# A change to a kernel

A Trainium2 kernel in raw Bass. Each change is traced through the code before it is run; then its result is given, and at the end why.

## The inputs

From the reference program:

~~~python
D_MODEL = 1024
BATCH = 1
SEQ = 256
DEPTH = 2
CONV_CH = D_MODEL // 2
CONV_WIDTH = 31
SB_HEADS = 8
SB_HEAD_DIM = 64
SB_WIDTH = SB_HEADS * SB_HEAD_DIM
Q_BLOCK = 128
EV_IN = 2 * CONV_CH + 3 * SB_WIDTH
EV_OUT_IN = CONV_CH + SB_WIDTH
LRU_WIDTH = D_MODEL
LRU_BLOCKS = 8
LRU_BLOCK_SIZE = LRU_WIDTH // LRU_BLOCKS
LRU_CONV_WIDTH = 4
LRU_C = 8.0
N_GROUPS = 4
EXPERTS_PER_GROUP = 4
N_EXPERTS = N_GROUPS * EXPERTS_PER_GROUP
TOP_K = 2
GROUP_SCORE_K = 2
D_FF_EXPERT = 512
MOE_BLOCK = 128
N_EVEN = (DEPTH + 1) // 2
N_ODD = DEPTH // 2
EPS = 1e-6
HEAD_DIM = 64
D_ATTN = 512
N_ATTN_HEADS = D_ATTN // HEAD_DIM
D_SGU = 512
N_SGU_GROUPS = 4
SGU_GROUP_DIM = D_SGU // N_SGU_GROUPS
CHUNK = 128
D_MIX = D_ATTN + D_SGU
D_IN = 3 * D_ATTN + 2 * D_SGU
D_FF = 2816
DILATED_PATTERNS = ((128, 1), (512, 4), (2048, 16))
ROPE_THETA = 500000.0
ROPE_DIM = HEAD_DIM // 4
NEG_INF = -1e30
_first_inputs = second_inputs
_narrow_inputs = second_inputs
_drawn_inputs = setup_inputs
def setup_inputs(seed=0):
    out = dict(first_inputs(seed))
    for name, value in second_inputs(seed + 1).items():
        if name != "x":
            out[name + "_2"] = value
    return out
def setup_inputs(seed=0):
    import zlib
    import numpy as np
    out = dict(_drawn_inputs(seed))
    spreads = {}
    factors = {'od_rg_b': 8.0, 'od_ig_b': 3.741}
    for name, (base, spread) in spreads.items():
        noise = np.random.default_rng([zlib.crc32(name.encode()), seed]).standard_normal(out[name].shape)
        drawn = base * np.exp(spread * noise) if base else spread * noise
        out[name] = __import__('jax').numpy.asarray(drawn.astype(out[name].dtype))
    for name, factor in factors.items():
        out[name] = (out[name] * factor).astype(out[name].dtype)
    return out
~~~

## The kernel

This version passes the check below. Parts that the changes do not touch are left out, as marked.

~~~python
from contextlib import ExitStack
import numpy as np
import concourse.bass as bass
from concourse import mybir
F32 = mybir.dt.float32
F32R = mybir.dt.float32r
ALU = mybir.AluOpType
ACT = mybir.ActivationFunctionType
X = mybir.AxisListType.X
T = 256
D = 1024
KC = D // 128
# ... lines 13 to 15 left out
CAP = 128
# ... lines 17 to 51 left out
    for th in range(2):
# ... lines 53 to 69 left out
def weight_plan():
    plan = []
    def by_cols(name, idx, rows, c0, n, split=True):
# ... lines 73 to 80 left out
        for half in range(2):
# ... lines 82 to 89 left out
    def square(name, idx, c0=0, n=2):
        for half in range(n):
# ... lines 92 to 108 left out
    def ffn(l, pre):
# ... lines 110 to 126 left out
        for half in (0, 1, 4, 2, 3):
# ... lines 128 to 151 left out
        self.where = {p[0]: i for i, p in enumerate(self.plan)}
# ... lines 153 to 166 left out
    def last(self, name, idx, c0, rows=D, n=512):
# ... lines 168 to 176 left out
class Own:
    def __init__(self, e, sem):
        self.e, self.sem, self.n = e, sem, 0
    def did(self, ins):
        ins.then_inc(self.sem, 1)
        self.n += 1
        return self.n
    def see(self, n=None):
        if n is None:
            n = self.n
        if n > 0:
            self.e.wait_ge(self.sem, n)
# ... lines 189 to 203 left out
def program(nc, A, out):
    ctx = ExitStack()
    with ctx:
        base = [(nc.sbuf_base + 63) // 64 * 64]
        def sb(name, *shape, dt=F32, at=None):
            where = base[0] if at is None else at
# ... lines 210 to 214 left out
        def S(name):
            name = PLACE.get(name, (name,))[0]
            if name not in sems:
                sems[name] = ctx.enter_context(nc.semaphore("s_" + name))
            return sems[name]
        def V(name, n):
            return S(name), PLACE.get(name, (name, 0))[1] + n
        W = Weights()
# ... lines 223 to 225 left out
        C, at = {}, 0
# ... lines 227 to 230 left out
        xres = sb("xres", 2, D)
        hT = [sb(f"hT{i}", KC, T, dt=F32R) for i in "hl"]
# ... lines 233 to 247 left out
        small = sb("small", 512)
# ... lines 249 to 267 left out
        banks = [ctx.enter_context(nc.psum_tensor(f"bank{i}", [128, 512], F32)) for i in range(8)]
        def region(at, *shape):
            n = int(np.prod(shape))
            a = arena[:, at:at + n]
            if len(shape) == 1:
                return a
            names = "abcd"[:len(shape)]
            return a.rearrange(f"p ({' '.join(names)}) -> p {' '.join(names)}", **dict(zip(names, shape)))
# ... lines 276 to 302 left out
        xn = region(12288, 2, D)
# ... lines 304 to 338 left out
        def quarter(th, nh):
            return xres[:, th, nh * 512:(nh + 1) * 512]
        def two(ap):
            return ap.rearrange("p (a n) -> p a n", a=2)
        def x_after(stage):
            out = {}
            for th in range(2):
                for nh in range(2):
                    if stage == "load":
                        out[th, nh] = S("x"), 16
                    elif stage in ("even", "odd"):
                        out[th, nh] = S(stage + "_x"), 2 * nh + th + 1
# ... lines 351 to 357 stand in the diff
        BEFORE = ("load", "even", "moe0", "odd", "moe1", "ffn0", "mix0", "ffn1", "ffn2", "mix1", "ffn3")
        NORM_MOD = (((0, 0), (0, 1)), ((0, 3), (0, 4)), ((1, 0), (1, 1)), ((1, 3), (1, 4)))
        norm_mods = [2 * max(MOD_ORDER.index(m) for m in p) + 2 for p in NORM_MOD]
# ... lines 361 to 364 left out
        FFN_TURN = (0, 2, 3, 5)
        def ffn_ends(f, g):
            l, pre = FFN[f]
# ... lines 368 to 373 stand in the diff
            return 32 * l + 4 * p + 2 * half + i + 1
        def hot_n(l, p):
            return 30 * l + 2 + 4 * p
        def sync_program(e):
# ... lines 378 to 382 left out
            for i, (key, is_split, k, n) in enumerate(plan):
                if i == W.where["mod_w", (0,), 0, 2 * D]:
# ... lines 385 to 391 left out
                if i >= NSLOT:
                    e.wait_ge(S("used"), i - NSLOT + 1)
                t, landed = raws[i % NSLOT], S(f"raw{i % NSLOT}")
                if key[0] == "gates":
                    for h, nm_ in enumerate(("od_rg_w", "od_ig_w")):
# ... lines 397 to 401 left out
                    a = a[ix]
                r0, c0 = key[2:]
                e.dma_start(shape_of(t, k, n), a[r0:r0 + 128 * k, c0:c0 + n].rearrange("(k p) n -> p k n", p=128)
# ... lines 405 to 413 stand in the diff
            return m, raws[i % NSLOT][:, 0:k * n], rounds[m % NHI][:, 0:k * n], rests[i % NSLOT][:, 0:k * n]
        class Ahead:
            def __init__(self):
                self.n = 0
            def to(self, i):
                todo = range(self.n, max(self.n, W.ahead[i]))
                self.n = max(self.n, W.ahead[i])
                return todo
        def act_split(e, ahead, i):
            for j in ahead.to(i):
                if j in W.nth:
                    m, raw, hi, lo = piece(j)
                    e.wait_ge(S(f"raw{j % NSLOT}"), W.landed[j])
                    if m >= NHI:
                        e.wait_ge(S("used"), W.split[m - NHI] + 1)
                    e.activation(hi, raw, ACT.Copy).then_inc(S("hi"), 1)
# ... lines 430 to 438 left out
        def mod_copy(e, q, copy):
            e.wait_ge(S("used"), mod_used(q))
# ... lines 441 to 462 left out
        def pool_program(e):
            def x_rms(k):
                e.wait_ge(S("x_ms"), k + 1)
                e.tensor_tensor(small[:, 6:8], small[:, 4:6], C["minushalf"][:, 0:2], ALU.pow).then_inc(S("x_rstd"), 1)
# ... lines 467 to 482 left out
            def power(at, sem):
                e.tensor_tensor(small[:, at + 2:at + 4], small[:, at:at + 2], C["minushalf"][:, 0:2], ALU.pow).then_inc(sem, 1)
# ... lines 485 to 490 left out
            x_rms(2)
            e.wait_ge(S("norm_T"), 9)
            e.memset(xb[:, :, 0:3], 0.0).then_inc(S("odd_pad"), 1)
            x_rms(3)
            moe(1)
            for l in range(2):
                x_rms(4 + FFN_TURN[2 * l])
                x_rms(5 + 3 * l)
                e.wait_ge(S("sgu_ms"), l + 1)
                power(100, S("sgu_rstd"))
                e.wait_ge(S("on_ms"), 2 * l + 1)
                power(104, S("on_rstd"))
# ... lines 503 to 509 stand in the diff
            def x_rms(k):
                xq = x_after(BEFORE[k])
                if BEFORE[k].startswith("moe"):
                    e.wait_ge(S("moe_out"), 4 * int(BEFORE[k][3]) + 4)
                for nh in range(2):
                    for th in range(2):
                        e.wait_ge(*xq[th, nh])
                        ins = e.activation(xn[:, th, nh * 512:(nh + 1) * 512], quarter(th, nh), ACT.Square,
                                           accum_out=small[:, 2 * th + nh:2 * th + nh + 1])
                ins.then_inc(S("x_sq"), 1)
            def copy(o, i):
                return e.activation(o, i, ACT.Copy)
            def norm_x(j):
                x_rms(j)
                e.wait_ge(S("x_rstd"), j + 1)
                for half in range(2):
                    h5 = slice(512 * half, 512 * half + 512)
                    e.activation(xn[:, 1, h5], xres[:, 1, h5], ACT.Copy, scale=small[:, 7:8]).then_inc(S("norm_xa"), 1)
            def norm_h(j, split):
                scale, shift = norm_scale[j]
                e.wait_ge(S("mod"), norm_mods[j])
                for n in (1, 3):
                    e.wait_ge(S("norm_T"), 4 * j + n + 1)
                    for i, c in enumerate(NORM_PAIRS[n]):
                        e.activation(hf[:, c, :], banks[n][:, i * T:(i + 1) * T], ACT.Identity, scale=scale[:, c:c + 1],
                                     bias=shift[:, c:c + 1]).then_inc(S("norm_ha"), 1)
                    if split:
                        e.wait_ge(S("norm_hv"), 4 * j + n + 1)
                        e.wait_ge(S("norm_ha"), 4 * j + n + 1)
                        h4 = slice(2 * n - 2, 2 * n + 2)
                        e.activation(hT[0][:, h4, :], hf[:, h4, :], ACT.Copy).then_inc(S("norm_hi"), 1)
            def turn(t):
# ... lines 542 to 549 stand in the diff
                e.activation(crow8, crow8, ACT.Silu).then_inc(S("silu"), 1)
                e.dma_start(cst[:, 128:273], A["constants"][:, 128:273]).then_inc(S("cst"), 16)
                e.dma_start(xres[:, :, :], A["x"].rearrange("a (t p) d -> p (a t) d", p=128)).then_inc(S("x"), 16)
                for k, names in enumerate(row_parts):
# ... lines 554 to 561 left out
                for dst, src in ((qkg[:, 0, :], A["ev_q_g"][0, :]), (qkg[:, 1, :], A["ev_k_g"][0, :]), (rb[:, :], A["router_b"])):
                    e.dma_start(dst, src.partition_broadcast(128)).then_inc(S("bc"), 16)
# ... lines 564 to 569 left out
            def even():
                ev = lambda c0: W.last("ev_in_w", (0,), c0)
                out = lambda r, nh: W.where["ev_out_w", (0,), r, nh * 512]
                def projected(c0, dst, b, sem):
                    act_split(e, ahead, ev(c0))
                    e.wait_ge(S("used"), ev(c0) + 1)
                    for th in range(2):
                        e.activation(dst[:, th, :], banks[b + th][:, :], ACT.Copy).then_inc(sem, 1)
# ... lines 578 to 581 left out
                def turned(g, dst, b):
                    for pr in range(2):
                        e.wait_ge(*V("even_qkT", 2 * g + pr + 1))
                        e.activation(dst[:, pr * 2:pr * 2 + 2, :], two(banks[b + pr][:, :]), ACT.Copy).then_inc(S(f"even_qk{g}"), 1)
                act_split(e, ahead, ev(512))
                e.wait_ge(S("used"), ev(512) + 1)
# ... lines 588 to 623 left out
                e.activation(usq, eu, ACT.Square).then_inc(S("even_usq"), 1)
                e.wait_ge(*V("even_var", 1))
                e.activation(sq[:, 0:T], banks[1][:, 0:T], ACT.Sqrt, scale=1.0 / 512, bias=eps).then_inc(S("even_usd"), 1)
# ... lines 627 to 631 left out
                e.activation(catT[0][:, 0:4, :], eu, ACT.Copy).then_inc(S("even_uh"), 1)
# ... lines 633 to 638 left out
            def moe(l):
                e.wait_ge(S("score"), l + 1)
                e.activation(sm(0, 32), banks[0][:, 0:32], ACT.Sigmoid).then_inc(S("gate_score"), 1)
                for i in range(4):
                    th, cs = i // 2, slice(512 * (i % 2), 512 * (i % 2) + 512)
                    e.wait_ge(S("tok_T"), 4 * l + i + 1)
                    e.activation(htok[0][:, th, cs], banks[4 + i][:, :], ACT.Copy).then_inc(S("tok_hi"), 1)
# ... lines 646 to 649 left out
                e.activation(gr[:, :, :, 0], v2(sm(384, 32), 16), ACT.Copy).then_inc(S("gr_hi"), 1)
                def gathered(p, half, bs):
                    for i, b in enumerate(bs):
                        ch = 4 * half + 2 * i
                        e.wait_ge(S("xg"), x_n(l, p, half, i))
                        e.activation(xg[p % 2][0][:, ch:ch + 2, :], two(banks[b][:, :]), ACT.Copy).then_inc(S("xg_hi"), 1)
                def hidden(ex, b):
                    e.wait_ge(S("hid_T"), 16 * l + ex + 1)
                    e.activation(ug[0].rearrange("p f c -> p (f c)"), banks[b][:, 0:4 * CAP], ACT.Copy).then_inc(S("ug_hi"), 1)
                def down(ex):
                    at = W.where["ex_w2", (l, ex), 256, 0]
                    act_split(e, ahead, at)
                    for nh in range(2):
                        if nh == 0:
                            e.wait_ge(S("y_0"), 16 * l + ex + 1)
                        else:
                            e.wait_ge(S("used"), at + 1)
                        e.activation(yg[0][0:CAP, nh * 512:(nh + 1) * 512], banks[2 + nh][0:CAP, :], ACT.Copy,
                                     scale=gg[0:CAP, ex:ex + 1]).then_inc(S("yg_hi"), 1)
                gathered(0, 0, (2, 3))
                gathered(0, 1, (0, 1))
                for ex in range(NE):
# ... lines 672 to 676 left out
                    e.wait_ge(S("used"), w1 + 1)
# ... lines 678 to 715 left out
            def odd():
# ... lines 717 to 720 left out
                e.activation(N8(0), N8(0), ACT.Exp, scale=-1.0).then_inc(S("odd_lam"), 1)
                od = lambda c0: W.last("od_in_w", (0,), c0)
                for half in range(2):
                    at = od(D + half * 512)
                    act_split(e, ahead, at)
                    e.wait_ge(S("used"), at + 1)
# ... lines 727 to 730 left out
                for half in range(2):
                    at = od(half * 512)
                    act_split(e, ahead, at)
                    e.wait_ge(S("used"), at + 1)
# ... lines 735 to 738 left out
                for i in range(2):
                    e.wait_ge(*V("odd_xc", i + 1))
                    e.activation(catT[0][:, 4 * i:4 * i + 4, :], xc[:, 4 * i:4 * i + 4, :], ACT.Copy).then_inc(S("odd_xch"), 1)
                act_split(e, ahead, W.where["gates",])
                for ch in range(8):
                    for n, (dst, bias) in enumerate(((rr, "rgb"), (ii, "igb"))):
# ... lines 745 to 747 left out
                        else:
                            e.wait_ge(S("used"), W.where["gates",] + 1)
# ... lines 750 to 752 left out
                for i, h4 in enumerate(halves):
                    e.wait_ge(*V("odd_la", i + 1))
                    e.activation(tn[:, h4, :], rr[:, h4, :], ACT.Tanh, scale=-1.0).then_inc(S("odd_tanh"), 1)
# ... lines 756 to 761 left out
                for i, h4 in enumerate(halves):
                    e.wait_ge(*V("odd_m2", i + 1))
                    e.activation(tn[:, h4, :], tn[:, h4, :], ACT.Sqrt, scale=2.0).then_inc(S("odd_mult"), 1)
# ... lines 765 to 767 left out
                for i, h4 in enumerate(halves):
                    e.wait_ge(*V(f"odd_y{i}", 1))
                    e.activation(catT[0][:, h4, :], gy[:, h4, :], ACT.Copy).then_inc(S("odd_yh"), 1)
# ... lines 771 to 777 left out
            def ffn(f):
                turn(FFN_TURN[f])
                for g in range(6):
                    gate, up, down = ffn_ends(f, g)
                    act_split(e, ahead, gate)
                    if g == 0:
# ... lines 784 to 793 stand in the diff
                    if g:
                        act_split(e, ahead, ffn_ends(f, g - 1)[2])
# ... lines 796 to 808 stand in the diff
                    e.wait_ge(S("x_rstd"), 6 + 3 * l)
                    for th in range(2):
                        e.activation(dst[:, th, :], banks[b + th][:, :], func, scale=small[:, 6 + th:7 + th]).then_inc(sem, 1)
                def turned(g, dst):
                    for pr in range(2):
                        e.wait_ge(S("mix_qkT"), 4 * l + 2 * g + pr + 1)
                        e.activation(dst[:, pr * 2:pr * 2 + 2, :], two(banks[pr][:, :]), ACT.Copy).then_inc(S("mix_qk"), 1)
                def squares(src, sq_, at, sem):
                    for th in range(2):
                        ins = e.activation(sq_[:, th, :], src[:, th, :], ACT.Square, accum_out=small[:, at + th:at + th + 1])
                    ins.then_inc(sem, 1)
                def half_turned(part, among):
                    col = c2[("attn", "sgu")[part]]
                    for cc in range(4):
                        e.wait_ge(S("cat_T"), 8 * l + 4 * (1 - part) + cc + 1)
                        e.activation(catT[0][:, 4 * part + cc, :], banks[among[cc % 2]][:, 0:T], ACT.Copy,
                                     scale=col[:, l * 4 + cc:l * 4 + cc + 1]).then_inc(S("cat_hi"), 1)
# ... lines 826 to 853 left out
                def turn_p(n):
                    e.wait_ge(S("mix_PT"), 8 * l + n + 1)
                    e.activation(PT[:, n % 4, :], banks[6 + n % 2][:, :], ACT.Copy).then_inc(S("mix_P"), 1)
# ... lines 857 to 859 left out
                e.activation(wsT, banks[4][:, :].rearrange("p (g t) -> p g t", g=4), ACT.Copy).then_inc(S("sgu_w"), 1)
# ... lines 861 to 877 left out
                for nh in range(2):
                    act_split(e, ahead, W.where["w_out_2", (l,), 0, nh * 512])
# ... lines 880 to 885 left out
            moe(1)
            for l in range(2):
                ffn(2 * l)
# ... lines 889 to 895 stand in the diff
            def split_to(i):
                dve_split(e, ahead, i)
            def tt(o, a, b, op):
                return e.tensor_tensor(o, a, b, op)
            def ts(o, a, s1, s2, op0, op1=None):
                if s2 is None:
                    return e.tensor_scalar(o, a, s1, None, op0)
                return e.tensor_scalar(o, a, s1, s2, op0, op1)
            def stt(o, a, s, b, op0, op1):
                return e.scalar_tensor_tensor(out=o, in0=a, scalar=s, in1=b, op0=op0, op1=op1)
            def mean_square(at, n, of):
                return ts(small[:, at:at + n], small[:, at:at + n], 1.0 / of, EPS, ALU.mult, ALU.add)
            def x_rms(k):
                e.wait_ge(S("x_sq"), k + 1)
                own.did(e.tensor_reduce(small[:, 4:6], v2(small[:, 0:4], 2), X, ALU.add))
                own.see()
                mean_square(4, 2, D).then_inc(S("x_ms"), 1)
            def norm_x(j):
                x_rms(j)
                e.wait_ge(S("x_rstd"), j + 1)
                for half in range(2):
                    h5 = slice(512 * half, 512 * half + 512)
                    ts(xn[:, 0, h5], xres[:, 0, h5], small[:, 6:7], None, ALU.mult).then_inc(S("norm_xv"), 1)
            def norm_h(j, split):
                scale, shift = norm_scale[j]
                e.wait_ge(S("mod"), norm_mods[j])
                for n in (0, 2):
                    e.wait_ge(S("norm_T"), 4 * j + n + 1)
                    for i, c in enumerate(NORM_PAIRS[n]):
                        ts(hf[:, c, :], banks[n][:, i * T:(i + 1) * T], scale[:, c:c + 1], shift[:, c:c + 1], ALU.mult, ALU.add
                           ).then_inc(S("norm_hv"), 1)
                    if split:
                        h4 = slice(2 * n, 2 * n + 4)
                        e.wait_ge(S("norm_hi"), 2 * (j // 2) + n // 2 + 1)
                        tt(hT[1][:, h4, :], hf[:, h4, :], hT[0][:, h4, :].bitcast(F32), ALU.subtract).then_inc(S("norm_lo"), 1)
# ... lines 931 to 940 stand in the diff
                    split_to(at)
                    e.wait_ge(S("used"), at + 1)
                    e.wait_ge(S("mod"), mods)
                    for th in range(2):
                        tmp = acc[:, th, nh * 512:(nh + 1) * 512]
                        own.did(tt(tmp, banks[4 + 2 * nh + th][:, :], gate[:, nh * 512:(nh + 1) * 512], ALU.mult))
                        own.see()
                        tt(quarter(th, nh), quarter(th, nh), tmp, ALU.add).then_inc(S(stage + "_x"), 1)
# ... lines 949 to 964 left out
            def even():
# ... lines 966 to 991 left out
                def head_squares(g):
# ... lines 993 to 995 left out
                    e.tensor_reduce(ss[g], sv, X, ALU.add).then_inc(S(f"even_ss{g}"), 1)
# ... lines 997 to 1024 left out
                for par in range(2):
                    e.wait_ge(*V("even_ln", par + 1))
                    for i in range(3 * par, 3 * par + 3):
# ... lines 1028 to 1030 left out
                        tt(d, d, bc(C["below"], d.shape[1]), ALU.mult).then_inc(S("even_L"), 1)
                mod_vector(e, own, 7)
                conv(2)
                for n, i in enumerate((2, 0, 1, 5, 3, 4)):
                    d = diag(L[:, i, :], i % 3)
                    e.wait_ge(*V("even_R", 3 * (n // 3) + 3))
                    tt(d, diag(banks[i][:, :], i % 3), bc(C["negdiag"], d.shape[1]), ALU.add).then_inc(S("even_d"), 1)
# ... lines 1038 to 1055 left out
                stt(eu, bc(banks[0][:, 0:T], 4), -1.0 / 512, eu, ALU.mult, ALU.add).then_inc(S("even_uc"), 1)
# ... lines 1057 to 1069 left out
            def moe(l):
# ... lines 1071 to 1134 left out
                def down(ex):
# ... lines 1136 to 1145 left out
                for ex in range(NE):
# ... lines 1147 to 1152 left out
                    e.tensor_reduce(gg[0:CAP, ex:ex + 1], banks[1][0:CAP, 256:258], X, ALU.add).then_inc(S("gate_hot"), 1)
# ... lines 1154 to 1160 left out
                    e.wait_ge(S("used"), w3 + 1)
# ... lines 1162 to 1179 left out
                with e.If(e.value_load(flag[0:1, 0:1])):
                    e.wait_ge(S("moe_xp"), 2 * l + 2)
                    u = region(8192, 4, T)
                    for ex in range(NE):
                        for i in range(2):
                            dst = u[:, 2 * i:2 * i + 2, :].rearrange("p f t -> p (f t)")
                            e.wait_ge(S(f"late{l}_s"), 2 * ex + i + 1)
                            tt(dst, dst, banks[2 + i][:, :], ALU.mult).then_inc(S(f"late{l}_u"), 1)
# ... lines 1188 to 1196 left out
            def odd():
# ... lines 1198 to 1257 left out
                for i, h4 in enumerate(halves):
# ... lines 1259 to 1268 left out
                    split_to(out(0, i))
# ... lines 1270 to 1273 left out
            def ffn(f):
                turn(FFN_TURN[f])
                for g in range(6):
                    gate, up, down = ffn_ends(f, g)
                    split_to(gate)
                    if g == 0:
                        e.wait_ge(S("x_rstd"), 5 + FFN_TURN[f])
# ... lines 1281 to 1288 stand in the diff
                        else:
# ... lines 1290 to 1295 stand in the diff
                        else:
                            e.wait_ge(S("ffn_b0"), 10 * f + 2 * g + 2)
                        own.did(tt(uf, uf, banks[2 + i][:, :], ALU.mult))
                        own.see()
                        tt(uf, uf, rms_row, ALU.mult).then_inc(S("ffn_u"), 1)
                        hi, lo = (x[:, g % 2, 2 * i:2 * i + 2, :].rearrange("p f t -> p (f t)") for x in uT)
                        e.wait_ge(S("ffn_uh"), u_n(f, g, i))
                        tt(lo, uf, hi.bitcast(F32), ALU.subtract).then_inc(S("ffn_ul"), 1)
# ... lines 1304 to 1316 stand in the diff
                split_to(win(0))
                split_to(win(1))
                cs = [bc(v2(C[n], 8), 8, 2) for n in ("cos", "sin")]
                for n, src in ((0, m_q), (1, m_k)):
                    hv = src.rearrange("p t (h d) -> p t h d", d=64)
                    x1, x2 = hv[:, :, :, 0:8], hv[:, :, :, 8:16]
                    R = [region(7168 + i * 128, 2, 8, 8) for i in range(4)]
                    e.wait_ge(S("mix_q"), 4 * l + 2 * n + 2)
                    own.did(tt(R[0], x1, cs[0], ALU.mult))
                    own.did(tt(R[1], x2, cs[1], ALU.mult))
                    own.did(tt(R[2], x1, cs[1], ALU.mult))
# ... lines 1328 to 1333 left out
                def rest():
# ... lines 1335 to 1346 left out
                    mean_square(100, 2, 512).then_inc(S("sgu_ms"), 1)
# ... lines 1348 to 1371 left out
                    mean_square(104, 2, 512).then_inc(S("on_ms"), 1)
# ... lines 1373 to 1378 left out
                def half_turned(part, among):
                    col = c2[("attn", "sgu")[part]]
                    for cc in range(4):
                        hi, lo = pair(catT, slice(None), 4 * part + cc)
                        e.wait_ge(S("cat_hi"), 8 * l + 4 * (1 - part) + cc + 1)
                        stt(lo, banks[among[cc % 2]][:, 0:T], col[:, l * 4 + cc:l * 4 + cc + 1], hi.bitcast(F32),
                            ALU.mult, ALU.subtract).then_inc(S("cat_lo"), 1)
                def out_half(part, nh):
# ... lines 1387 to 1399 stand in the diff
                    e.wait_ge(S("mix_z"), 8 * l + n + 1)
                    if n >= 4:
                        e.wait_ge(S("mix_PT"), 8 * l + n - 3)
                    own.did(stt(P, banks[n % 2][:, :].rearrange("p (m k) -> p m k", m=2), 0.125,
                                bc(C["neg"][:, th * T:(th + 1) * T], 2), ALU.mult, ALU.add))
                    own.see()
                    e.tensor_reduce(nm[:, 2 * n:2 * n + 2], P, X, ALU.max, negate=True).then_inc(S("mix_m"), 1)
                def weigh(n):
# ... lines 1408 to 1410 left out
                    tt(P, P, bc(C["cnt"][:, th * T:(th + 1) * T], 2), ALU.mult).then_inc(S("mix_p"), 1)
# ... lines 1412 to 1436 left out
                mean_square(108, 2, 512).then_inc(S("on_ms"), 1)
# ... lines 1438 to 1444 left out
            odd()
            moe(1)
            for l in range(2):
# ... lines 1448 to 1459 stand in the diff
                i = at[0]
                at[0] += 1
                assert plan[i][0] == key, (plan[i][0], key)
                _, is_split, k, n = plan[i]
                if is_split:
                    e.wait_ge(S("lo"), W.nth[i] + 1)
                    return i, k, [shape_of(rounds[W.nth[i] % NHI], k, n), shape_of(rests[i % NSLOT], k, n)]
                e.wait_ge(S(f"raw{i % NSLOT}"), W.landed[i])
                return i, k, [shape_of(raws[i % NSLOT], k, n)]
            def pieces(name, idx, rows, c0, n):
                kg = min(GRAN // n, rows // 128)
                for r in range(0, rows // 128, kg):
                    yield (r, *take(name, idx, r * 128, c0))
            def tr(o, i):
                return e.transpose(o, i, ident)
            def tok_major(src, name, idx, c0, bs, chunk_ready=None, first=None):
                for r, i, k, views in pieces(name, idx, D, c0, 512):
                    for th, b in enumerate(bs):
                        for c in range(k):
                            if chunk_ready is not None and th == 0:
                                e.wait_ge(*chunk_ready(r + c))
# ... lines 1481 to 1487 stand in the diff
                        for c in range(k):
                            if chunk_ready is not None and f == 0:
                                e.wait_ge(*chunk_ready(r + c))
                            ins = mm3(e, o, [x[:, c, f * 128:(f + 1) * 128] for x in views], [x[:, r + c, :] for x in hT],
                                      r + c == 0 and f % 2 == 0, r + c == KC - 1)
# ... lines 1493 to 1498 stand in the diff
                    b, row = banks[sum_bank(q)], mrow[:, q % 2, :]
                    e.wait_ge(S("mod_row"), q + 1)
                    if q in GATES:
# ... lines 1502 to 1507 left out
            def mods_to(point):
                for q in range(made[0], UPTO[point]):
# ... lines 1510 to 1515 left out
                    for r, i, k, views in pieces("mod_w", (l,), D, v * D + half * 512, 512):
                        for c in range(k):
                            ins = mm(e, b[32 * c:32 * c + 32, :], cond32[:, r + c, :], views[0][:, c, :], r == 0, r > 0)
                        ins.then_inc(S("used"), 1)
                made[0] = UPTO[point]
            def norm(j):
                for n, cs in enumerate(NORM_PAIRS):
                    e.wait_ge(S("norm_xv"), 2 * j + n // 2 + 1)
                    e.wait_ge(S("norm_xa"), 2 * j + n // 2 + 1)
                    for i, c in enumerate(cs):
                        for th in range(2):
                            ins = tr(banks[n][:, i * T + th * 128:i * T + (th + 1) * 128], xn[:, th, c * 128:(c + 1) * 128])
                    ins.then_inc(S("norm_T"), 1)
            def part(name, r0, nh, start, stop):
                i, k, views = take(name, (0,), r0, nh * 512)
                for th in range(2):
                    for c in range(k):
# ... lines 1533 to 1549 stand in the diff
                e.transpose(banks[0][:, 0:8], crow8, ident[0:8, 0:8]).then_inc(S("cond_T"), 1)
                mods_to("start")
                e.wait_ge(S("rows"), row_dmas)
# ... lines 1553 to 1559 left out
            def even():
# ... lines 1561 to 1574 left out
                for r, i, k, views in pieces("ev_in_w", (0,), D, 2048, 512):
# ... lines 1576 to 1579 left out
                    ins.then_inc(S("used"), 1)
# ... lines 1581 to 1608 left out
                for ch in range(4):
                    b, c0 = banks[ch // 2], (ch % 2) * T
# ... lines 1611 to 1643 left out
            def moe(l):
# ... lines 1645 to 1687 left out
                def rows_times(name, ex, b, between):
                    for r, i, k, views in pieces(name, (l, ex), D, 0, 512):
# ... lines 1690 to 1693 left out
                        ins.then_inc(S("used"), 1)
# ... lines 1695 to 1702 left out
                def down(ex):
                    e.wait_ge(S("ug_lo"), 16 * l + ex + 1)
                    for r in (0, 2):
# ... lines 1706 to 1712 left out
                        ins.then_inc(S("used"), 1)
# ... lines 1714 to 1790 left out
            def odd():
# ... lines 1792 to 1799 left out
                for ch in range(8):
                    e.wait_ge(*V("odd_xcl", ch // 4 + 1))
                    for n in range(2):
# ... lines 1803 to 1809 left out
                        else:
                            ins.then_inc(S("used"), 1)
# ... lines 1812 to 1815 left out
                part("od_out_w", 0, 0, True, False)
                e.wait_ge(S("mod"), UPTO["odd"])
                part("od_out_w", 0, 1, True, False)
                e.wait_ge(*V("odd_yl1", 1))
                for nh in range(2):
                    part("od_out_w", 512, nh, False, True)
                e.wait_ge(S("odd_x"), 2)
                mods_to("x3")
                norm(3)
# ... lines 1825 to 1844 stand in the diff
                    n = 512 if g < 5 else 256
# ... lines 1846 to 1852 stand in the diff
                            for th in range(2):
                                ins = mm(e, banks[4][:, half * T + th * 128:half * T + (th + 1) * 128], ones, dg[:, th, :],
                                         half + th == 0, True)
                        ins.then_inc(S("ffn_spread"), 1)
                    else:
                        e.wait_ge(S("ffn_u"), u_n(f, g - 1, 1))
                    chan_major(pre + "_w_up_2", (l,), g * 512, n, (2, 3), None, S("ffn_b0"))
                    if g:
                        down(g - 1)
# ... lines 1862 to 1868 stand in the diff
                        for th, b in enumerate(bs):
                            for c in range(k):
                                if chunk_ready is not None and th == 0:
                                    e.wait_ge(*chunk_ready(r + c))
                                ins = mm3(e, banks[b][:, :], [x[:, r + c, th * 128:(th + 1) * 128] for x in hT],
# ... lines 1874 to 1880 stand in the diff
                e.wait_ge(S("mix_q"), 4 * l + 2)
                e.wait_ge(S("sgu_in"), 48 * (l + 1))
                for g in range(4):
                    ins = tr(banks[4][:, g * 128:(g + 1) * 128], wsr[:, g, :])
                ins.then_inc(S("sgu_T"), 1)
                pg = proj(4, (2, 3))
                for n, src in ((0, m_q), (1, m_k)):
                    next(pg)
# ... lines 1889 to 1931 left out
                def half_turned(src, part, among):
                    for cc in range(4):
                        if cc >= 2:
                            e.wait_ge(S("cat_lo"), 8 * l + 4 * (1 - part) + cc - 1)
                        for th in range(2):
                            ins = tr(banks[among[cc % 2]][:, th * 128:(th + 1) * 128], src[:, th, cc * 128:(cc + 1) * 128])
                        ins.then_inc(S("cat_T"), 1)
                def out_half(part, nh):
                    i, k, views = take("w_out_2", (l,), part * 512, nh * 512)
                    e.wait_ge(S("cat_lo"), 8 * l + 4 * (1 - part) + 4)
                    if part == 0:
                        e.wait_ge(S("mix_x"), 8 * l + 2 * nh + 2)
# ... lines 1944 to 1952 stand in the diff
                    e.wait_ge(S("mix_g"), 2 * l + 2)
                    yield next(pv_)
                    yield next(pv_)
                    e.wait_ge(S("mix_v"), 2 * l + 2)
                    yield next(pu_)
                    yield next(pu_)
# ... lines 1959 to 1990 left out
                next(side)
# ... lines 1992 to 1997 left out
            start()
            even()
            moe(0)
# ... lines 2001 to 2006 stand in the diff
                ffn(2 * l + 1)
        block = ctx.enter_context(nc.Block())
        @block.sync
        def _(e):
            sync_program(e)
        @block.gpsimd
        def _(e):
            pool_program(e)
        @block.scalar
        def _(e):
            act_program(e)
        @block.vector
        def _(e):
            dve_program(e)
        @block.tensor
        def _(e):
# ... lines 2023 to 2041 left out
~~~

## The check

Each version is built for the chip and then run in the instruction-level simulator with its race detector on. The run must end, and the outputs must be finite and agree with the reference within bounds. A version can fail by a data race, a semaphore race, a deadlock, NaN or inf, wrong values, a read of memory that it has not written, or a refusal by the build. The simulator fills memory that was never written with NaN and refuses most reads of bytes that still belong to an earlier tile. The race detector takes semaphore waits and drains, with what follows from them, as order. Queue order serves between TensorE's matmuls and transposes, except in the row-tile case below; on another engine it does not order a compute instruction's write after an earlier compute instruction's read, whatever the distance. It also counts as data races, when nothing orders them, two engines on one PSUM bank and 32-partition quadrant, reads included; two matmuls from different row tiles of one tiling mode into one bank and quadrant; and two Pool instructions in which different Q7 cores both read or both write the same 16 partitions, the cores being counted from each operand's start partition. A wait on an engine's compute instruction covers its earlier compute instructions. Most reads of SBUF or PSUM bytes last written under another tensor's name are refused, padding included.

## Change 1, to the kernel above

~~~diff
--- before.py
+++ after.py
@@ -351,7 +351,7 @@
                     elif stage in ("moe0", "moe1"):
                         out[th, nh] = S("moe_xv" if th else "moe_xp"), 2 * int(stage[3]) + nh + 1
                     elif stage.startswith("ffn"):
-                        out[th, nh] = S("ffn_x"), 4 * int(stage[3]) + 2 * th + nh + 1
+                        out[th, nh] = S("ffn_x"), 4 * int(stage[3]) + 2 * nh + th + 1
                     else:
                         out[th, nh] = S("mix_x"), 8 * int(stage[3]) + 4 + 2 * nh + th + 1
             return out
@@ -368,6 +368,11 @@
             n = 512 if g < 5 else 256
             down = W.where[pre + "_w_down_2", (l,), g * 512 + (256 if g < 5 else 0), 0]
             return W.last(pre + "_w_gate_2", (l,), g * 512, n=n), W.last(pre + "_w_up_2", (l,), g * 512, n=n), down
+        LAST_DOWN = ((0, 2, 1, 3), (0, 2, 1, 3), (0, 2, 1, 3), (0, 1, 2, 3))
+        AFTER_FFN = (1, 3, 4, None)
+        def turned_at(t, c):
+            b = ((0, 1, 2, 3), (6, 7, 4, 5))[t in (2, 5)][c // 2]
+            return banks[b][:, (c % 2) * T:(c % 2 + 1) * T]
         def u_n(f, g, i):
             return 11 * f + 2 * g + i + 1
         def x_n(l, p, half, i):
@@ -405,9 +410,11 @@
                             ).then_inc(landed, 16)
             dst = out.rearrange("a (t p) d -> p (a t) d", p=128)
             for th in range(2):
-                e.wait_ge(S("fin"), th + 1)
-                e.dma_start(dst[:, th, :], xn[:, th, :]).then_inc(S("out"), 16)
-            e.wait_ge(S("out"), 32)
+                for nh in range(2):
+                    e.wait_ge(S("fin"), 2 * th + nh + 1)
+                    h5 = slice(512 * nh, 512 * nh + 512)
+                    e.dma_start(dst[:, th, h5], xn[:, th, h5]).then_inc(S("out"), 16)
+            e.wait_ge(S("out"), 64)
         def piece(i):
             key, is_split, k, n = plan[i]
             m = W.nth[i]
@@ -503,7 +510,10 @@
                 e.wait_ge(S("on_ms"), 2 * l + 2)
                 power(108, S("on_rstd"))
                 x_rms(4 + FFN_TURN[2 * l + 1])
-            x_rms(10)
+            for th in range(2):
+                e.wait_ge(S("x_ms"), 11 + th)
+                e.tensor_tensor(small[:, 6 + th:7 + th], small[:, 4 + th:5 + th], C["minushalf"][:, 0:1], ALU.pow
+                                ).then_inc(S("x_rstd"), 1)
         def act_program(e):
             ahead = Ahead()
             own = Own(e, S("act"))
@@ -542,8 +552,7 @@
                 scale = turn_scale[t]
                 for c in range(KC):
                     e.wait_ge(S("turned"), KC * t + c + 1)
-                    e.activation(hT[0][:, c, :], banks[c % 4][:, 0:T], ACT.Copy, scale=scale[:, c:c + 1]
-                                 ).then_inc(S("turn_hi"), 1)
+                    e.activation(hT[0][:, c, :], turned_at(t, c), ACT.Copy, scale=scale[:, c:c + 1]).then_inc(S("turn_hi"), 1)
                 x_rms(4 + t)
             def start():
                 e.wait_ge(S("c"), 32)
@@ -784,10 +793,13 @@
                         e.wait_ge(S("ffn_spread"), f + 1)
                         e.activation(rms_row, banks[4][:, :], ACT.Copy).then_inc(S("ffn_row"), 1)
                     act_split(e, ahead, up)
-                    for i in range(2 if g < 5 else 1):
+                    halves_ = range(2 if g < 5 else 1)
+                    for i in halves_:
                         uf = region(7168 + 512 * i, 512)
                         e.wait_ge(S("ffn_a"), u_n(f, g, i))
                         e.activation(uf, uf, ACT.Silu).then_inc(S("ffn_silu"), 1)
+                    for i in halves_:
+                        uf = region(7168 + 512 * i, 512)
                         e.wait_ge(S("ffn_u"), u_n(f, g, i))
                         e.activation(uT[0][:, g % 2, 2 * i:2 * i + 2, :].rearrange("p f t -> p (f t)"), uf, ACT.Copy
                                      ).then_inc(S("ffn_uh"), 1)
@@ -796,13 +808,10 @@
                 act_split(e, ahead, down)
             def mixer(l):
                 win = lambda n: W.last("w_in_2", (l,), n * 512)
-                for th in range(2):
-                    for nh in range(2):
-                        e.wait_ge(*x_after(f"ffn{2 * l}")[th, nh])
+                turn(1 + 3 * l)
                 e.dma_start(lng, A["sgu_ln_g_2"][l, :].partition_broadcast(128)).then_inc(S("sgu_in"), 16)
                 e.dma_start(lnb, A["sgu_ln_b_2"][l, :].partition_broadcast(128)).then_inc(S("sgu_in"), 16)
                 e.dma_start(wsr, A["sgu_w_2"][l].rearrange("g t s -> t g s")).then_inc(S("sgu_in"), 16)
-                turn(1 + 3 * l)
                 def projected(n, dst, func, b, sem):
                     act_split(e, ahead, win(n))
                     e.wait_ge(S("used"), win(n) + 1)
@@ -889,7 +898,12 @@
                 mixer(l)
                 ffn(2 * l + 1)
             e.dma_start(region(0, D), A["final_norm_2"].partition_broadcast(128)).then_inc(S("x"), 16)
-            x_rms(10)
+            for th in range(2):
+                for nh in range(2):
+                    e.wait_ge(S("ffn_x"), 12 + 2 * th + nh + 1)
+                    ins = e.activation(xn[:, th, nh * 512:(nh + 1) * 512], quarter(th, nh), ACT.Square,
+                                       accum_out=small[:, 2 * th + nh:2 * th + nh + 1])
+                ins.then_inc(S("x_sq"), 1)
         def dve_program(e):
             ahead = Ahead()
             own = Own(e, S("dve"))
@@ -931,10 +945,31 @@
             def turn(t):
                 scale = turn_scale[t]
                 for c in range(KC):
+                    if c == 4 and t in (1, 3, 4):
+                        ffn_x((1, 3, 4).index(t), 3)
+                    if c == 4 and t in (2, 5):
+                        mix_last(t // 3)
                     e.wait_ge(S("turn_hi"), KC * t + c + 1)
-                    stt(hT[1][:, c, :], banks[c % 4][:, 0:T], scale[:, c:c + 1], hT[0][:, c, :].bitcast(F32),
+                    stt(hT[1][:, c, :], turned_at(t, c), scale[:, c:c + 1], hT[0][:, c, :].bitcast(F32),
                         ALU.mult, ALU.subtract).then_inc(S("turn_lo"), 1)
                 x_rms(4 + t)
+            def ffn_x(f, n):
+                j = LAST_DOWN[f][n]
+                if n < 3:
+                    e.wait_ge(S("ffn_y"), 3 * f + n + 1)
+                else:
+                    e.wait_ge(S("used"), ffn_ends(f, 5)[2] + 1)
+                o = quarter(j // 2, j % 2)
+                stt(o, banks[4 + j][:, :], 0.5, o, ALU.mult, ALU.add).then_inc(S("ffn_x"), 1)
+            def out_x(l, part, nh, th):
+                a = (110, 106)[part] + th
+                o = quarter(th, nh)
+                if part == 0:
+                    e.wait_ge(S("mix_x"), 8 * l + 2 * nh + th + 1)
+                stt(o, banks[2 * nh + th][:, :], small[:, a:a + 1], o, ALU.mult, ALU.add).then_inc(S("mix_x"), 1)
+            def mix_last(l):
+                e.wait_ge(S("used"), W.where["w_out_2", (l,), 0, 512] + 1)
+                out_x(l, 0, 1, 1)
             def residual(stage, name, r, gate, mods):
                 for nh in range(2):
                     at = W.where[name, (0,), r, nh * 512]
@@ -1281,8 +1316,9 @@
                         for th in range(2):
                             ins = ts(dg[:, th, :], ident, small[:, 6 + th:7 + th], None, ALU.mult)
                         ins.then_inc(S("ffn_dg"), 1)
-                    split_to(up)
-                    for i in range(2 if g < 5 else 1):
+                    split_to(up - 1)
+                    halves_ = range(2 if g < 5 else 1)
+                    for i in halves_:
                         uf = region(7168 + 512 * i, 512)
                         if g == 5 or i:
                             e.wait_ge(S("used"), gate + 1)
@@ -1290,6 +1326,9 @@
                             e.wait_ge(S("ffn_b0"), 10 * f + 2 * g + 1)
                         e.wait_ge(S("ffn_row"), f + 1)
                         tt(uf, banks[i][:, :], rms_row, ALU.mult).then_inc(S("ffn_a"), 1)
+                    split_to(up)
+                    for i in halves_:
+                        uf = region(7168 + 512 * i, 512)
                         e.wait_ge(S("ffn_silu"), u_n(f, g, i))
                         if g == 5 or i:
                             e.wait_ge(S("used"), up + 1)
@@ -1304,13 +1343,8 @@
                     if g:
                         split_to(ffn_ends(f, g - 1)[2])
                 split_to(down)
-                for i in range(4):
-                    if i < 3:
-                        e.wait_ge(S("ffn_y"), 3 * f + i + 1)
-                    else:
-                        e.wait_ge(S("used"), down + 1)
-                    o = quarter(i // 2, i % 2)
-                    stt(o, banks[4 + i][:, :], 0.5, o, ALU.mult, ALU.add).then_inc(S("ffn_x"), 1)
+                for n in range(3):
+                    ffn_x(f, n)
             def mixer(l):
                 win = lambda n: W.last("w_in_2", (l,), n * 512)
                 turn(1 + 3 * l)
@@ -1387,13 +1421,13 @@
                     at = W.where["w_out_2", (l,), part * 512, nh * 512]
                     split_to(at)
                     e.wait_ge(S("on_rstd"), 2 * l + 2 - part)
+                    if part == 0 and nh == 1:
+                        e.wait_ge(S("mix_half"), l + 1)
+                        out_x(l, 0, 1, 0)
+                        return
                     e.wait_ge(S("used"), at + 1)
                     for th in range(2):
-                        a = (110, 106)[part] + th
-                        o = quarter(th, nh)
-                        if part == 0:
-                            e.wait_ge(S("mix_x"), 8 * l + 2 * nh + th + 1)
-                        stt(o, banks[2 * nh + th][:, :], small[:, a:a + 1], o, ALU.mult, ALU.add).then_inc(S("mix_x"), 1)
+                        out_x(l, part, nh, th)
                 def soft(n):
                     th = jobs[n][0]
                     P = Px[:, n % 4, :].rearrange("p (m k) -> p m k", m=2)
@@ -1448,12 +1482,22 @@
                 ffn(2 * l)
                 mixer(l)
                 ffn(2 * l + 1)
-            x_rms(10)
-            e.wait_ge(S("x_rstd"), 11)
-            e.wait_ge(S("x"), 32)
+            def last_ms(th):
+                e.wait_ge(S("x_sq"), 11 + th)
+                own.did(e.tensor_reduce(small[:, 4 + th:5 + th], small[:, 2 * th:2 * th + 2], X, ALU.add))
+                own.see()
+                mean_square(4 + th, 1, D).then_inc(S("x_ms"), 1)
+            last_ms(0)
+            ffn_x(3, 3)
             for th in range(2):
-                stt(xn[:, th, :], xres[:, th, :], small[:, 6 + th:7 + th], region(0, D), ALU.mult, ALU.mult
-                    ).then_inc(S("fin"), 1)
+                if th:
+                    last_ms(1)
+                e.wait_ge(S("x_rstd"), 11 + th)
+                e.wait_ge(S("x"), 32)
+                for nh in range(2):
+                    h5 = slice(512 * nh, 512 * nh + 512)
+                    stt(xn[:, th, h5], xres[:, th, h5], small[:, 6 + th:7 + th], region(0, D)[:, h5], ALU.mult, ALU.mult
+                        ).then_inc(S("fin"), 1)
         def pe_program(e):
             at = [0]
             def take(*key):
@@ -1481,7 +1525,7 @@
                             ins = mm3(e, banks[b][:, :], [x[:, r + c, th * 128:(th + 1) * 128] for x in src],
                                       [x[:, c, :] for x in views], r + c == 0, r + c == KC - 1)
                     ins.then_inc(S("used"), 1)
-            def chan_major(name, idx, c0, n, bs, chunk_ready=None, bank0=None):
+            def chan_major(name, idx, c0, n, bs, chunk_ready=None, bank0=None, first=None):
                 for r, i, k, views in pieces(name, idx, D, c0, n):
                     for f in range(n // 128):
                         o = banks[bs[f // 2]][:, (f % 2) * T:(f % 2 + 1) * T]
@@ -1493,6 +1537,8 @@
                         if bank0 is not None and f == 1 and n > 256 and r + k == KC:
                             ins.then_inc(bank0, 1)
                     ins.then_inc(S("used"), 1)
+                    if first is not None and r == 0:
+                        first()
             made, summed = [0], [0]
             def mod_sums(n):
                 for q in range(summed[0], n):
@@ -1533,17 +1579,13 @@
                         ins = mm3(e, banks[4 + 2 * nh + th][:, :], [x[:, r0 // 128 + c, th * 128:(th + 1) * 128] for x in catT],
                                   [x[:, c, :] for x in views], start and c == 0, stop and c == k - 1)
                 ins.then_inc(S("used"), 1)
-            def turn(t):
+            def turn_half(t, half):
                 xq = x_after(BEFORE[4 + t])
-                for c in range(KC):
-                    e.wait_ge(*xq[0, c // 4])
-                    e.wait_ge(*xq[1, c // 4])
-                    if c >= 4:
-                        e.wait_ge(S("turn_lo"), KC * t + c - 3)
-                    elif c >= 2 and t in (2, 5):
-                        e.wait_ge(*xq[c - 2, 1])
+                e.wait_ge(*xq[0, half])
+                e.wait_ge(*xq[1, half])
+                for c in range(4 * half, 4 * half + 4):
                     for th in range(2):
-                        ins = tr(banks[c % 4][:, th * 128:(th + 1) * 128], xres[:, th, c * 128:(c + 1) * 128])
+                        ins = tr(turned_at(t, c)[:, th * 128:(th + 1) * 128], xres[:, th, c * 128:(c + 1) * 128])
                     ins.then_inc(S("turned"), 1)
             def start():
                 e.wait_ge(S("silu"), 1)
@@ -1825,20 +1867,21 @@
             def ffn(f):
                 l, pre = FFN[f]
                 t = FFN_TURN[f]
-                turn(t)
                 def down(g):
                     nf = 4 if g < 5 else 2
                     e.wait_ge(S("ffn_row"), f + 1)
                     for r in range(0, nf, 2):
                         i, k, views = take(pre + "_w_down_2", (l,), g * 512 + r * 128, 0)
                         e.wait_ge(S("ffn_ul"), u_n(f, g, r // 2))
-                        for j in range(4):
+                        for n, j in enumerate(LAST_DOWN[f] if g == 5 else range(4)):
                             th, nh = j // 2, j % 2
+                            if g == 5 and n == 3 and f < 3:
+                                turn_half(AFTER_FFN[f], 0)
                             for ff in range(r, r + 2):
                                 ins = mm3(e, banks[4 + j][:, :], [x[:, g % 2, ff, th * 128:(th + 1) * 128] for x in uT],
                                           [x[:, ff - r, nh * 512:(nh + 1) * 512] for x in views],
                                           g == 0 and ff == 0, g == 5 and ff == nf - 1)
-                            if g == 5 and j < 3:
+                            if g == 5 and n < 3:
                                 ins.then_inc(S("ffn_y"), 1)
                         ins.then_inc(S("used"), 1)
                 for g in range(6):
@@ -1846,7 +1889,8 @@
                     if g:
                         e.wait_ge(S("ffn_a"), u_n(f, g - 1, 1))
                     chan_major(pre + "_w_gate_2", (l,), g * 512, n, (0, 1),
-                               (lambda c: (S("turn_lo"), KC * t + max(c, 5) + 1)) if g == 0 else None, S("ffn_b0"))
+                               (lambda c: (S("turn_lo"), KC * t + max(c, 1) + 1)) if g == 0 else None, S("ffn_b0"),
+                               (lambda: turn_half(t, 1)) if g == 0 else None)
                     if g == 0:
                         e.wait_ge(S("ffn_dg"), f + 1)
                         for half in range(2):
@@ -1862,7 +1906,7 @@
                 down(5)
             def mixer(l):
                 t = 1 + 3 * l
-                turn(t)
+                e.wait_ge(*x_after(BEFORE[4 + t])[0, 1])
                 ready = lambda c: (S("turn_lo"), KC * t + c + 1)
                 def proj(n, bs, chunk_ready=None):
                     for r, i, k, views in pieces("w_in_2", (l,), D, n * 512, 512):
@@ -1874,7 +1918,10 @@
                                           [x[:, c, :] for x in views], r + c == 0, r + c == KC - 1)
                         ins.then_inc(S("used"), 1)
                         yield
-                for _ in proj(0, (4, 5), ready):
+                p0 = proj(0, (4, 5), ready)
+                next(p0)
+                turn_half(t, 1)
+                for _ in p0:
                     pass
                 for _ in proj(1, (6, 7)):
                     pass
@@ -1944,9 +1991,13 @@
                     elif nh == 0:
                         e.wait_ge(S("mix_m"), 8 * l + 8)
                     for th in range(2):
+                        if part == 0 and nh == 1 and th == 1:
+                            turn_half(2 + 3 * l, 0)
                         for c in range(4):
                             ins = mm3(e, banks[2 * nh + th][:, :], [x[:, 4 * part + c, th * 128:(th + 1) * 128] for x in catT],
                                       [x[:, c, :] for x in views], c == 0, c == 3)
+                        if part == 0 and nh == 1 and th == 0:
+                            ins.then_inc(S("mix_half"), 1)
                     ins.then_inc(S("used"), 1)
                 def rest():
                     pv_, pu_ = proj(2, (2, 3)), proj(3, (2, 3))
@@ -2001,6 +2052,7 @@
             norm(2)
             odd()
             moe(1)
+            turn_half(0, 0)
             for l in range(2):
                 ffn(2 * l)
                 mixer(l)
~~~

### Trace

1. Hunks in order.
 - `x_after`: ffn counts become `4f + 2*nh + th + 1`.
 - New `LAST_DOWN`, `AFTER_FFN`, `turned_at`: turn chunk c goes to bank (0,1,2,3)[c//2], or (6,7,4,5)[c//2] for t in (2,5), column half c%2.
 - Sync: four output DMAs on `fin` 1..4, `out` 64.
 - Pool: the last rms is done per th, `x_ms` 11 and 12.
 - ACT `turn` reads `turned_at`.
 - ACT ffn: both Silus, then both copies.
 - ACT mixer: four waits removed, `turn` moved before the three DMAs, squares per th at the end.
 - DVE `turn` reads `turned_at` and runs `ffn_x(…,3)` or `mix_last` at c == 4. `ffn_x`, `out_x` and `mix_last` are new.
 - DVE ffn: `split_to(up - 1)`, both `ffn_a`, then `split_to(up)`. Three `ffn_x` at the end.
 - DVE `out_half` waits on the new `mix_half`. The final norm is done per th and half.
 - PE: `chan_major` gains `first`, and `turn` becomes `turn_half`, placed inside the last down, the gate, the mixer and `out_half`.

2. Do the counts of `ffn_x` agree? With j = 2*th + nh, `LAST_DOWN` (0,2,1,3) gives (th,nh) = (0,0),(1,0),(0,1),(1,1), which is position 2nh+th. For f = 3 the order is 0,1,2,3, and ACT waits `12 + 2 * th + nh + 1`. Both agree. For mix, `out_x` increments 8l+5, 6, 7 and then `mix_last` gives 8l+8, matching `8l + 4 + 2nh + th + 1`.

3. Does the half turn inside `down(5)` hang? At n == 3 PE waits `ffn_x` 4f+1 and 4f+2. DVE raises them after `ffn_y` 3f+1 and 3f+2, which PE attached to the matmuls of n = 0 and 1. DVE's fourth update waits for `used`, raised by PE after the half turn; DVE reaches it at c == 4, needing only `turned` 8t+4. No cycle there. The banks written, 0 and 1, were last read by the `ffn_a` multiplies, which `ffn_ul` covers.

4. PSUM sharing inside a turn. ACT does:
 `e.wait_ge(S("turned"), KC * t + c + 1)`
 `e.activation(hT[0][:, c, :], turned_at(t, c), …)`
 PE does, per c, two transposes into `turned_at(t, c)` and then `ins.then_inc(S("turned"), 1)`, with no wait between chunks.
 Take t = 0, half 0. c = 0 writes bank 0 columns 0:256 and raises `turned` to 1. c = 1 writes bank 0 columns 256:512 straight after. When `turned` is 1, ACT may read bank 0 columns 0:256 on all 128 partitions while PE writes the other half of the same bank.
 Does a line order them? PE's only waits in `turn_half` are `xq[0, half]` and `xq[1, half]`, both before the loop. ACT waits for `turned` 1, not 2. Nothing orders chunk 1's transposes against ACT's read of chunk 0.

5. Do disjoint columns save it? The Trainium skill's PSUM page states that collisions are by bank and 32-partition quadrant, whether the bytes coincide or not, and advises guarding by bank rather than by address. All four quadrants are in common here. The check counts this too.

6. The second pair in the same bank: DVE waits `turn_hi` 8t+c+1 and reads `turned_at(t, c)`. At c = 0 it reads bank 0 once `turn_hi` is 1. ACT at c = 1 waits only for `turned` 2 and also reads bank 0. ACT has no wait on `turn_lo`, so two engines read one bank and quadrant unordered; reads against reads count. The middle trips c = 2, 3 and c = 4, 5 repeat this in banks 1 and 2, or banks 7 and 4 for t in (2,5). The last trip c = 6, 7 repeats it in bank 3, or bank 5 for t in (2,5).

7. Was this absent before? The removed layout used `banks[c % 4]`, so adjacent chunks lay in different banks. A bank was reused only at c+4, behind `e.wait_ge(S("turn_lo"), KC * t + c - 3)`. The new packing removes both the separation and that wait. `norm` packs two chunks per bank, but raises `norm_T` only after the whole bank, and its banks 0, 2 go to DVE and 1, 3 to ACT. So the packing there is guarded differently.

8. Gate against turn: for t in (0,3) the gate's first matmul into bank 0 waits `turn_lo` 8t+2, so both chunks of bank 0 have been read by then. Bank 1 starts at f = 2, after c = 3 waited for `turn_lo` 8t+4. Half 1 goes to banks 2 and 3, untouched by the gate.

9. Does PE's first gate piece, now ahead of half 1, have its split weights? DVE sits in `turn` until half 1, so the piece must already be split by the preceding `split_to`. That depends on `W.ahead`, whose making is left out. It stays open and is not used for the verdict.

10. Mixer: `proj(0, (4, 5))` follows a wait on `ffn_x` 4f+3, after DVE's reads of banks 4, 6 and 5. Banks 6 and 7 come after `turn_half(t, 1)`, which waits 4f+4. The moved DMAs follow `turn`, whose `x_rms` waits for all four quarters, so the four removed waits are still covered.

11. FFN reorder: DVE does both `ffn_a` before waiting on any Silu, and ACT does both Silus before waiting on `ffn_u`; the two uf regions are 512 apart. No circular wait among them.

12. Tail: `x_sq`, `x_ms` and `x_rstd` run 10, 11, 12. DVE's write of `xn[:, 0]` follows `x_rstd` 11, hence ACT's squares of th 0; th 1 follows 12. `fin` rises 1..4 in the DMAs' order, and `small[:, 4]` is rewritten after `x_rstd` 10 covered Pool's read.

13. Ranking: steps 4 and 6 are unordered on every schedule and in every turn, first at t = 0 straight after `moe(1)`. The lookahead in step 9 is only a possibility. The expected first failure is the race detector reporting PE's transpose of chunk 1, or DVE's read of chunk 0, against ACT in bank 0.

Verdict before the run: it fails with a data race (chance of passing: 6 in 100).

### Result

The version failed with a data race.

~~~text
PsumBankConflict: PSUM bank conflict (core 0): Activation READ(bank0) and the earlier PE WRITE(bank0) both use PSUM bank 0, partitions 0-31, and nothing orders them: the earlier instruction is PE instruction #4765 and engine Activation is only synchronized with PE instructions through #4763.
Prior Instruction I-16774 :  PE Matmult out=[dt.float32@bank0_set+384:[[512, 128], [1, 128]]] in=[dt.float32@cst_49_set:[[1985, 128], [1, 128]], dt.float32@xres_50_set+1152:[[2048, 128], [1, 128]]] start_tensor_calc=True stop_tensor_calc=True is_transpose=True tile_size=(128, 128) tile_position=(0, 0)  update:S[s_turned]++1
Current Instruction I-3059 : ACT Activation wait:S[s_turned]>=1 out=[dt.float32r@hTh_51_set:[[2048, 128], [1, 256]]] in=[dt.float32@bank0_set:[[512, 128], [1, 256]], 0, dt.float32@cols_62_set+328:[[512, 128], [1, 1]], 0] func=ActivationFunctionType.Copy  update:S[s_turn_hi]++1
~~~

## Trying a fix

Steps 4 to 6 found this fault. PE #4765, the `turned` transpose into bank 0 at offset 384, belongs to chunk 1; ACT's wait for `turned` 1 orders it only through #4763. Both readers must wait per bank: ACT for both chunks' transposes, DVE for both ACT reads.

~~~diff
--- before.py
+++ after.py
@@ -552,5 +552,5 @@
                 scale = turn_scale[t]
                 for c in range(KC):
-                    e.wait_ge(S("turned"), KC * t + c + 1)
+                    e.wait_ge(S("turned"), KC * t + c // 2 * 2 + 2)
                     e.activation(hT[0][:, c, :], turned_at(t, c), ACT.Copy, scale=scale[:, c:c + 1]).then_inc(S("turn_hi"), 1)
                 x_rms(4 + t)
@@ -950,5 +950,5 @@
                     if c == 4 and t in (2, 5):
                         mix_last(t // 3)
-                    e.wait_ge(S("turn_hi"), KC * t + c + 1)
+                    e.wait_ge(S("turn_hi"), KC * t + c // 2 * 2 + 2)
                     stt(hT[1][:, c, :], turned_at(t, c), scale[:, c:c + 1], hT[0][:, c, :].bitcast(F32),
                         ALU.mult, ALU.subtract).then_inc(S("turn_lo"), 1)
~~~

ACT enters a bank only after its fourth transpose, and DVE only after ACT's second read, so each bank passes from PE to ACT to DVE. Every pair lies inside one half, and PE issues a half without an inner wait, so the larger counts add no cycle. The semaphore totals stay. The open risk is the weight lookahead of step 9: the first gate or mixer piece needs its split before half 1, and left-out tables decide that. Chance of passing: 77 in 100.

The patched version failed with a data race.

~~~text
RaceCondition: Single-core race (core 0)
WRITE(arena_71) without proper synchronization with prior op READ(arena_71) which is DVE instruction #904, but this WRITE is only synchronized with DVE instructions through #903.
Prior Instruction I-6550 : DVE TensorTensor wait:S[s_ffn_uh]>=2 out=[dt.float32r@uTl_56_set+512:[[2048, 128], [1, 512]]] in=[dt.float32@arena_71_set+7680:[[14336, 128], [1, 512]], dt.float32@uTh_55_set+512:[[2048, 128], [1, 512]]] op=AluOpType.subtract  update:S[s_ffn_ul]++1
Current Instruction I-6562 : DVE TensorTensor wait:S[s_ffn_row]>=1 out=[dt.float32@arena_71_set+7680:[[14336, 128], [1, 512]]] in=[dt.float32@bank1_set:[[512, 128], [1, 512]], dt.float32@arena_71_set+9216:[[14336, 128], [1, 512]]] op=AluOpType.mult  update:S[s_ffn_a]++1
~~~

### A second try, on top of the first

The bank fault of the first try is gone; a second fault that it hid now shows. DVE's `ffn_a` product (I-6562) overwrites `uf` at arena 7680, i = 1 of group 1, while DVE #904, group 0's last subtract (`ffn_ul`, `ffn_uh` >= 2), may still read it; order reaches only #903. Formerly `ffn_a` of i = 0 and the wait for its `ffn_silu` came first. ACT's Silu waits for that product, which follows #904, so the wait covered the read. Change 1 moved both products ahead of every `ffn_silu` wait. A repair must supply DVE's own completion: `ffn_ul` at `u_n(f, g - 1, 1)` before the product loop, keeping the new order. The first try's two waits stay. At g = 0, the waits in the turn between already cover the previous FFN's reads.

~~~diff
--- before.py
+++ after.py
@@ -1318,4 +1318,6 @@
                         ins.then_inc(S("ffn_dg"), 1)
                     split_to(up - 1)
+                    if g:
+                        e.wait_ge(S("ffn_ul"), u_n(f, g - 1, 1))
                     halves_ = range(2 if g < 5 else 1)
                     for i in halves_:
~~~

The value is 11f + 2g, exactly what DVE has issued on `ffn_ul` by then, so the wait needs nothing later and cannot close a cycle. It orders both regions' rewrites after the subtracts. Group 5 waits for 11f + 10, group 4's second half, which holds. ACT's copies are covered through `ffn_uh`. The run got past the first turn and gate, which eases the lookahead worry; later mixer turns and the split tail remain untested. Chance of passing: 77 in 100.

The patched version passed the check.

The last run passes, so both faults are cured in the simulator, though the patched version was not run on a chip. It gives up ACT's read of a bank's first chunk during PE's second, and DVE's read during ACT's second. The `ffn_ul` wait also holds back the i = 0 product, which needs only the subtract of i = 0; group 5 has no other product. DVE's `turn_hi` wait was never tested alone.

## Why change 1 failed

Two rules decide the case. The first is the check's: two engines on one PSUM bank and 32-partition quadrant, with nothing to order them, are a data race, reads included. The Trainium skill's PSUM page says the same, disjoint columns included. The old layout used `banks[c % 4]` and reused a bank only after `e.wait_ge(S("turn_lo"), KC * t + c - 3)`.

By that page a run on the chip could suffer too: if the accesses overlap in time, they raise PSUM_COLLISION and the colliding readers mostly get wrong data.

The second is also the check's: outside TensorE, queue order does not order a compute instruction's write after an earlier compute instruction's read on the same engine. In the FFN the old single loop supplied that order by a round trip through ACT: the `ffn_silu` wait of i = 0 stood before the product of i = 1. Splitting the loop removed it, and the wait on DVE's own `ffn_ul` restores it directly.

The trace in hindsight. Step 4 decided the first fault and holds: it paired ACT's read after `turned` 1 with PE's chunk 1 in bank 0.

Step 6's ACT and DVE reads of one bank were not what the first run reported; the patched version orders them by the `turn_hi` wait for both chunks.

Step 11 tested the FFN reorder only for circular waits. It did not ask whether moving both `ffn_a` multiplies ahead of the `ffn_silu` waits loses the order of DVE's own read of `uf` before the next group's write. The second run shows that it does.

Step 9's split-weight doubt rested on left-out lines; the patched version keeps that order and ends, so it does not hang there. Step 8's `turn_lo` 8t+4 before bank 1 assumes four chunks per piece, and `GRAN` is not printed.

To carry over. When a change packs two separately signalled PE outputs into one PSUM bank, check that the second write and every reader of the first are ordered, and that readers of the bank on different engines are ordered too, since disjoint columns give no protection. When it splits one loop into two on an engine, check also which waits used to cover a later overwrite.
